# Attention phase: pacing of the deferred q/k evacuations, order of the filler projections, and naming of the output-projection PSUM tiles

A Trainium2 kernel in Tile, reviewed for correctness before it was run.

## The reference

~~~python
import math
import jax, jax.numpy as jnp
from jax import lax
import numpy as np
D_MODEL = 1024
BATCH = 1
SEQ = 512
DEPTH = 2
GRID_W = 64
D_FF = 2816
N_AB = (DEPTH + 1) // 2
N_C = DEPTH // 2
D_POOL = D_MODEL // 2
POOL_WINDOWS = (2, 4, 8, 16)
N_POOL_GROUPS = len(POOL_WINDOWS)
POOL_GROUP = D_POOL // N_POOL_GROUPS
D_SSM = D_MODEL - D_POOL
SSM_GROUP = 16
N_SSM_GROUPS = D_SSM // SSM_GROUP
SSM_STATE = 64
N_HEADS = 16
HEAD_DIM = D_MODEL // N_HEADS
D_ATTN = N_HEADS * HEAD_DIM
MAX_KH = 8
KW = 16
RMS_EPS = 1e-6
DT_MIN = 1e-3
DT_MAX = 1e-1
A_RE_MAX = -1e-4
kernel_name = 'hybrid_pool_s5_natten_macaron'
F32 = jnp.float32
def rms_norm(x, g):
    xf = x.astype(F32)
    y = xf * lax.rsqrt(jnp.mean(xf * xf, axis=-1, keepdims=True) + RMS_EPS)
    return (y * g.astype(F32)).astype(x.dtype)
def swiglu_ffn(x, w_gate, w_up, w_down):
    return (jax.nn.silu(x @ w_gate) * (x @ w_up)) @ w_down
def pool_mixer(u, w_grp, scale):
    bsz, L, _ = u.shape
    uf = u.astype(F32)
    cs = jnp.concatenate([jnp.zeros((bsz, 1, D_POOL), F32), jnp.cumsum(uf, axis=1)], axis=1)
    t = jnp.arange(L)
    outs = []
    for gi, w in enumerate(POOL_WINDOWS):
        lo = w // 2
        hi = w - 1 - lo
        start = jnp.clip(t - lo, 0, L)
        end = jnp.clip(t + hi + 1, 0, L)
        c0, c1 = gi * POOL_GROUP, (gi + 1) * POOL_GROUP
        csg = cs[:, :, c0:c1]
        cnt = (end - start).astype(F32)[None, :, None]
        outs.append((csg[:, end] - csg[:, start]) / cnt - uf[:, :, c0:c1])
    p = jnp.stack(outs, axis=2)
    y = jnp.einsum('blgc,gcd->blgd', p, w_grp.astype(F32)).reshape(bsz, L, D_POOL)
    return (y * scale.astype(F32)).astype(u.dtype)
def ssm_scan_dir(u, a_re, a_im, log_dt, b_re, b_im, c_re, c_im):
    L = u.shape[0]
    a_re = jnp.minimum(a_re.astype(F32), A_RE_MAX)
    a_im = a_im.astype(F32)
    dt = jnp.exp(log_dt.astype(F32))[:, None]
    mag = jnp.exp(a_re * dt)
    lam_re = mag * jnp.cos(a_im * dt)
    lam_im = mag * jnp.sin(a_im * dt)
    num_re = lam_re - 1.0
    num_im = lam_im
    den = a_re * a_re + a_im * a_im
    f_re = ((num_re * a_re + num_im * a_im) / den)[..., None]
    f_im = ((num_im * a_re - num_re * a_im) / den)[..., None]
    b_re = b_re.astype(F32)
    b_im = b_im.astype(F32)
    bb_re = f_re * b_re - f_im * b_im
    bb_im = f_re * b_im + f_im * b_re
    x_re = jnp.einsum('lbgh,gph->lbgp', u, bb_re)
    x_im = jnp.einsum('lbgh,gph->lbgp', u, bb_im)
    shp = (L, 1) + lam_re.shape
    l_re = jnp.broadcast_to(lam_re[None, None], shp)
    l_im = jnp.broadcast_to(lam_im[None, None], shp)
    def combine(e1, e2):
        a1r, a1i, b1r, b1i = e1
        a2r, a2i, b2r, b2i = e2
        return (a2r * a1r - a2i * a1i,
                a2r * a1i + a2i * a1r,
                a2r * b1r - a2i * b1i + b2r,
                a2r * b1i + a2i * b1r + b2i)
    _, _, s_re, s_im = lax.associative_scan(combine, (l_re, l_im, x_re, x_im), axis=0)
    return (jnp.einsum('lbgp,ghp->lbgh', s_re, c_re.astype(F32))
            - jnp.einsum('lbgp,ghp->lbgh', s_im, c_im.astype(F32)))
def s5_mixer(u, a_re, a_im, log_dt, b_re, b_im, c_re, c_im, d_skip, w_glu, b_glu):
    bsz, L, _ = u.shape
    uf = u.astype(F32)
    ug = jnp.transpose(uf.reshape(bsz, L, N_SSM_GROUPS, SSM_GROUP), (1, 0, 2, 3))
    y_f = ssm_scan_dir(ug, a_re[0], a_im[0], log_dt[0], b_re[0], b_im[0], c_re[0], c_im[0])
    y_b = jnp.flip(ssm_scan_dir(jnp.flip(ug, axis=0), a_re[1], a_im[1], log_dt[1],
                                b_re[1], b_im[1], c_re[1], c_im[1]), axis=0)
    y = jnp.transpose(y_f + y_b, (1, 0, 2, 3)).reshape(bsz, L, D_SSM) + d_skip.astype(F32) * uf
    y = jax.nn.gelu(y)
    y = y * jax.nn.sigmoid(y @ w_glu.astype(F32) + b_glu.astype(F32))
    return y.astype(u.dtype)
def neighborhood_attention(h, w_qkv, rpb, w_out):
    bsz, L, _ = h.shape
    rows = L // GRID_W
    kh = min(MAX_KH, rows)
    qkv = (h @ w_qkv).reshape(bsz, rows, GRID_W, 3, N_HEADS, HEAD_DIM)
    q = qkv[:, :, :, 0] * (HEAD_DIM ** -0.5)
    k = qkv[:, :, :, 1]
    v = qkv[:, :, :, 2]
    col = jnp.arange(GRID_W)
    col_start = jnp.clip(col - KW // 2, 0, GRID_W - KW)
    col_idx = col_start[:, None] + jnp.arange(KW)[None, :]
    col_bias_idx = col_idx - col[:, None] + (KW - 1)
    rpb_c = rpb.astype(F32)[:, :, col_bias_idx]
    def row_step(r):
        r0 = jnp.clip(r - kh // 2, 0, rows - kh)
        q_r = lax.dynamic_index_in_dim(q, r, axis=1, keepdims=False)
        k_band = lax.dynamic_slice_in_dim(k, r0, kh, axis=1)
        v_band = lax.dynamic_slice_in_dim(v, r0, kh, axis=1)
        k_nb = k_band[:, :, col_idx]
        v_nb = v_band[:, :, col_idx]
        row_bias_idx = r0 + jnp.arange(kh) - r + (MAX_KH - 1)
        bias = jnp.transpose(jnp.take(rpb_c, row_bias_idx, axis=1), (0, 2, 1, 3))
        s = jnp.einsum('bqhd,biqjhd->bhqij', q_r, k_nb).astype(F32) + bias[None]
        p = jax.nn.softmax(s.reshape(bsz, N_HEADS, GRID_W, kh * KW), axis=-1)
        p = p.reshape(bsz, N_HEADS, GRID_W, kh, KW).astype(v.dtype)
        return jnp.einsum('bhqij,biqjhd->bqhd', p, v_nb)
    o = lax.map(row_step, jnp.arange(rows))
    o = jnp.transpose(o, (1, 0, 2, 3, 4)).reshape(bsz, L, D_ATTN)
    return o @ w_out
def setup_inputs(seed: int = 0) -> dict:
    key = jax.random.key(seed)
    ks = jax.random.split(key, 24)
    nrm = jax.random.normal
    G, P, H = N_SSM_GROUPS, SSM_STATE, SSM_GROUP
    x = nrm(ks[0], (BATCH, SEQ, D_MODEL), F32)
    norm_g = 1.0 + 0.02 * nrm(ks[1], (DEPTH, 6, D_MODEL), F32)
    ffn_w_gate = nrm(ks[2], (DEPTH, 2, D_MODEL, D_FF), F32) * D_MODEL ** -0.5
    ffn_w_up = nrm(ks[3], (DEPTH, 2, D_MODEL, D_FF), F32) * D_MODEL ** -0.5
    ffn_w_down = nrm(ks[4], (DEPTH, 2, D_FF, D_MODEL), F32) * D_FF ** -0.5
    ab_w_in = nrm(ks[5], (N_AB, D_MODEL, D_POOL + D_SSM), F32) * D_MODEL ** -0.5
    pool_w = nrm(ks[6], (N_AB, N_POOL_GROUPS, POOL_GROUP, POOL_GROUP), F32) * POOL_GROUP ** -0.5
    pool_scale = 1.0 + 0.02 * nrm(ks[7], (N_AB, D_POOL), F32)
    n_idx = jnp.arange(P, dtype=F32)
    ssm_A_re = -0.5 + 0.01 * nrm(ks[8], (N_AB, 2, G, P), F32)
    ssm_A_im = math.pi * n_idx + 0.01 * nrm(ks[9], (N_AB, 2, G, P), F32)
    ssm_log_dt = jax.random.uniform(ks[10], (N_AB, 2, G), F32, math.log(DT_MIN), math.log(DT_MAX))
    ssm_B_re = nrm(ks[11], (N_AB, 2, G, P, H), F32) * (2.0 * H) ** -0.5
    ssm_B_im = nrm(ks[12], (N_AB, 2, G, P, H), F32) * (2.0 * H) ** -0.5
    ssm_C_re = nrm(ks[13], (N_AB, 2, G, H, P), F32) * (2.0 * P) ** -0.5
    ssm_C_im = nrm(ks[14], (N_AB, 2, G, H, P), F32) * (2.0 * P) ** -0.5
    ssm_D = nrm(ks[15], (N_AB, D_SSM), F32)
    ssm_w_glu = nrm(ks[16], (N_AB, D_SSM, D_SSM), F32) * D_SSM ** -0.5
    ssm_b_glu = 0.01 * nrm(ks[17], (N_AB, D_SSM), F32)
    ab_w_out = nrm(ks[18], (N_AB, D_POOL + D_SSM, D_MODEL), F32) * (D_POOL + D_SSM) ** -0.5
    na_w_qkv = nrm(ks[19], (N_C, D_MODEL, 3 * D_ATTN), F32) * D_MODEL ** -0.5
    na_rpb = 0.02 * nrm(ks[20], (N_C, N_HEADS, 2 * MAX_KH - 1, 2 * KW - 1), F32)
    na_w_out = nrm(ks[21], (N_C, D_ATTN, D_MODEL), F32) * D_ATTN ** -0.5
    return {'x': x, 'norm_g': norm_g, 'ffn_w_gate': ffn_w_gate, 'ffn_w_up': ffn_w_up,
            'ffn_w_down': ffn_w_down, 'ab_w_in': ab_w_in, 'pool_w': pool_w,
            'pool_scale': pool_scale, 'ssm_A_re': ssm_A_re, 'ssm_A_im': ssm_A_im,
            'ssm_log_dt': ssm_log_dt, 'ssm_B_re': ssm_B_re, 'ssm_B_im': ssm_B_im,
            'ssm_C_re': ssm_C_re, 'ssm_C_im': ssm_C_im, 'ssm_D': ssm_D,
            'ssm_w_glu': ssm_w_glu, 'ssm_b_glu': ssm_b_glu, 'ab_w_out': ab_w_out,
            'na_w_qkv': na_w_qkv, 'na_rpb': na_rpb, 'na_w_out': na_w_out}
def reference(x, norm_g, ffn_w_gate, ffn_w_up, ffn_w_down, ab_w_in, pool_w, pool_scale,
              ssm_A_re, ssm_A_im, ssm_log_dt, ssm_B_re, ssm_B_im, ssm_C_re, ssm_C_im,
              ssm_D, ssm_w_glu, ssm_b_glu, ab_w_out, na_w_qkv, na_rpb, na_w_out):
    h = x
    for layer in range(DEPTH):
        g = norm_g[layer]
        f = swiglu_ffn(rms_norm(h, g[0]), ffn_w_gate[layer, 0], ffn_w_up[layer, 0], ffn_w_down[layer, 0])
        h = h + 0.5 * rms_norm(f, g[1])
        hn = rms_norm(h, g[2])
        i = layer // 2
        if layer % 2 == 0:
            z = hn @ ab_w_in[i]
            ya = pool_mixer(z[..., :D_POOL], pool_w[i], pool_scale[i])
            yb = s5_mixer(z[..., D_POOL:], ssm_A_re[i], ssm_A_im[i], ssm_log_dt[i],
                          ssm_B_re[i], ssm_B_im[i], ssm_C_re[i], ssm_C_im[i],
                          ssm_D[i], ssm_w_glu[i], ssm_b_glu[i])
            m = jnp.concatenate([ya, yb], axis=-1) @ ab_w_out[i]
        else:
            m = neighborhood_attention(hn, na_w_qkv[i], na_rpb[i], na_w_out[i])
        h = h + rms_norm(m, g[3])
        f = swiglu_ffn(rms_norm(h, g[4]), ffn_w_gate[layer, 1], ffn_w_up[layer, 1], ffn_w_down[layer, 1])
        h = h + 0.5 * rms_norm(f, g[5])
    return h
_first_inputs = setup_inputs
def setup_inputs(seed=0):
    import zlib
    import numpy as np
    out = dict(_first_inputs(seed))
    spreads = {}
    factors = {'pool_scale': 34.494,
     'ssm_A_re': 200.0,
     'ssm_B_re': 23.467,
     'ssm_B_im': 23.287,
     'ssm_C_re': 22.848,
     'ssm_C_im': 23.5,
     'ssm_b_glu': 200.0,
     'na_rpb': 6.85,
     'ssm_w_glu': 3.367}
    for name, (base, spread) in spreads.items():
        noise = np.random.default_rng([zlib.crc32(name.encode()), seed]).standard_normal(out[name].shape)
        drawn = base * np.exp(spread * noise) if base else spread * noise
        out[name] = __import__('jax').numpy.asarray(drawn.astype(out[name].dtype))
    for name, factor in factors.items():
        out[name] = (out[name] * factor).astype(out[name].dtype)
    return out
_narrow_inputs = setup_inputs
def setup_inputs(seed=0):
    out = dict(_narrow_inputs(seed))
    wider = {'pool_scale': 3.43, 'ssm_A_re': 12.0, 'ssm_D': 3.33, 'ssm_b_glu': 4.45}
    for name, times in wider.items():
        mean = out[name].mean()
        out[name] = (mean + times * (out[name] - mean)).astype(out[name].dtype)
    return out
_drawn_inputs = setup_inputs
def setup_inputs(seed=0):
    import zlib
    import numpy as np
    out = dict(_drawn_inputs(seed))
    spreads = {}
    factors = {'ssm_A_re': 200.0,
     'ssm_A_im': 64.0,
     'ssm_log_dt': 40.504,
     'ssm_B_re': 24.576,
     'ssm_B_im': 24.112,
     'ssm_C_re': 24.552,
     'ssm_C_im': 24.688}
    for name, (base, spread) in spreads.items():
        noise = np.random.default_rng([zlib.crc32(name.encode()), seed]).standard_normal(out[name].shape)
        drawn = base * np.exp(spread * noise) if base else spread * noise
        out[name] = __import__('jax').numpy.asarray(drawn.astype(out[name].dtype))
    for name, factor in factors.items():
        out[name] = (out[name] * factor).astype(out[name].dtype)
    return out
~~~

## The kernel before

This version passed the check below.

Parts that the change does not touch are left out, as marked.

~~~python
from contextlib import ExitStack
from itertools import zip_longest
import concourse.bass as bass
import concourse.tile as tile
from concourse import mybir
F32 = mybir.dt.float32
F32R = mybir.dt.float32r
BF16 = mybir.dt.bfloat16
I32 = mybir.dt.int32
AF = mybir.ActivationFunctionType
ALU = mybir.AluOpType
PSUM = bass.MemoryType.PSUM
P = 128
D = 1024
KT = D // P
SEQ = 512
TT = SEQ // P
HALF = 512
NF = 22
NTAIL = 8
SSM_STEPS = (4, 4, 2, 1, 2, 2, 1, 2, 2, 1, 2, 2)
N_PLAIN = (14, 2)
SSM_UNITS = 5
HEAD_SCALE = 0.125
ROUND = 12582912.0
TWO_PI = (6.28125, 0.0019350051879882812, 3.019915981956753e-07)
SIN_C = (1.0 / 6227020800, -1.0 / 39916800, 1.0 / 362880, -1.0 / 5040, 1.0 / 120, -1.0 / 6)
COS_C = (1.0 / 20922789888000, -1.0 / 87178291200, 1.0 / 479001600, -1.0 / 3628800, 1.0 / 40320, -1.0 / 720,
         1.0 / 24, -0.5)
EPS = 1e-6
RSQRT_MAGIC = 1597463007.0
RSQRT_C = (1.0, -0.49999804, 0.37499923, -0.31405616, 0.27450607)
class Weights:
    BUFS = {"w_raw": 2, "w_u": 2}
# ... lines 35 to 48 left out
    def _load(self, tag=None):
# ... lines 50 to 52 left out
        t = pool.tile([P, n], F32, tag=tag, bufs=self.BUFS[tag], name=tag)
# ... lines 54 to 74 left out
    def sums_steps(self, z, h_engine=None):
# ... lines 76 to 85 left out
        if "s" not in z:
            z["s"] = s = self.fast.tile([P, 1024], F32, tag="w_s", bufs=1, name="w_s")
# ... lines 88 to 96 left out
    def hi(self):
# ... lines 98 to 100 left out
        hi, lo = (self.pool.tile([P, 1024], F32R, tag=t, bufs=self.n_split, name=t) for t in ("w_hi", "w_lo"))
# ... lines 102 to 144 left out
class Builder:
# ... lines 146 to 152 left out
    def bank(self, name):
        tag, bufs, n = self.psum_tags.get(name, ("ps", 8, 512))
        return self.psum.tile([P, n], F32, tag=tag, bufs=bufs, name=name)
    def new_psum(self, *halves, **tags):
        if self.psum is not None:
            self.psum.release()
        self.psum = self.tc.alloc_tile_pool(name="psum", space=PSUM, reuse_waits="tile")
# ... lines 160 to 162 left out
    def small(self, name, n=2):
        return self.base.tile([P, n], F32, tag="small_" + name, bufs=2, name=name)
# ... lines 165 to 167 left out
    def rsqrt_steps(self, v):
        V = self.nc.vector
# ... lines 170 to 186 left out
    def load_gpost(self, layer, k):
        self.gpost = self.base.tile([P, D], F32, tag="gpost", bufs=1, name="gpost")
        self.nc.sync.dma_start(self.gpost, self.ins["norm_g"][layer, k].partition_broadcast(P))
    def sumsq(self, out, src, scale, pool):
        junk = pool.tile([P, D], BF16, tag="junk", bufs=1, name="junk")
        self.nc.scalar.activation(out=junk[:, :src.shape[-1]], in_=src, func=AF.Square, scale=scale, accum_out=out)
    def chain_begin(self, pool, scale):
        self.c_pool, self.c_scale = pool, 1.0 / (32.0 * scale)
        self.c_eps = EPS / (scale * scale)
        self.fg = pool.tile([P, TT, D], F32, name="fg")
# ... lines 197 to 214 left out
    def residual(self, ts, parts=1):
        V = self.nc.vector
# ... lines 217 to 232 left out
    def pre_norm(self, pool, pair, s, gain, order):
# ... lines 234 to 237 left out
        xn = [pool.tile([P, D], F32, tag="xn", bufs=4, name="xn") for _ in range(2)]
# ... lines 239 to 244 left out
    def to_xT(self, xn, pair, gain, order, between, by_tile=False):
# ... lines 246 to 254 left out
        for b in range(KT // 2):
# ... lines 256 to 260 left out
            if b % 2 == 1:
                for kt in (2 * b - 2, 2 * b, 2 * b - 1, 2 * b + 1):
                    src = ps[kt // 2][:, kt % 2 * 256:(kt % 2 + 1) * 256]
                    if order == "mix":
                        src = src.rearrange("p (c j) -> p j c", j=8)
                    elif order == "att":
                        src = src.rearrange("p (r c) -> p c r", r=4)
                    hi, lo = (self.part(x[:, kt, :], order, pair) for x in self.xT)
                    g = self.gcol[:, gain * KT + kt:gain * KT + kt + 1]
                    nc.scalar.activation(out=hi, in_=src, func=AF.Copy, scale=g)
                    V.scalar_tensor_tensor(out=lo, in0=src, scalar=g, in1=hi.bitcast(F32),
                                           op0=ALU.mult, op1=ALU.subtract)
            if b == 1 and between:
                between()
    def part(self, x, order, pair):
# ... lines 276 to 282 left out
    k_order = (0, 2, 1, 3, 4, 6, 5, 7)
    def proj_steps(self, ps, w, order, pair=None):
        wv = [x.rearrange("p (k n) -> p k n", k=KT) for x in w]
        out = self.part(ps, order, pair)
        for i, k in enumerate(self.k_order):
            self.mm3(out, (wv[0][:, k], wv[1][:, k]), [self.part(x[:, k, :], order, pair) for x in self.xT],
                     i == 0, i == KT - 1)
            if i % 2:
                yield
    def proj(self, *args):
        for _ in self.proj_steps(*args):
            pass
    def first_proj(self, n, order, before, start=None, each=None, after=None):
        pending, free = before
        ws = [self.W.take() for _ in range(n)]
        pss = [self.bank("ps_p") for _ in range(n)]
        for pair in range(2):
            steps = [self.proj_steps(ps, w, order, pair) for ps, w in zip(pss, ws)]
            if pair == 0:
                for _ in zip_longest(*steps[:2]):
                    pass
            for i, ps in enumerate(pss):
                for _ in steps[i]:
                    pass
# ... lines 307 to 318 left out
    def split_evac(self, hi, lo, src, scale=None, later=None):
# ... lines 320 to 329 left out
        else:
            later.append(rest)
    def rows(self, ps, lhs, kt, t, w, j, start, stop):
        sl = slice(t * P, (t + 1) * P)
        self.mm3(ps, [x[:, sl] for x in lhs(kt)], [x[:, j * HALF:(j + 1) * HALF] for x in w], start, stop)
    def finish_rows(self, cp, psB, tail, kts, lhs, opened, nxt, free=lambda: None):
        nc = self.nc
        self.W.fill(self.W.n_split)
        n = 2 * len(tail)
        def product(i, t):
            w = tail[i // 2]
            self.rows(psB[t], lhs, kts[i], t, w, i % 2, not opened and i == 0, i == n - 1)
        def finish(ts, parts=1):
            for t, sl in self.residual(ts, parts):
# ... lines 344 to 347 left out
        for i in range(n):
            for t in (0, 1):
                product(i, t)
        self.post_pair(0, 1, psB)
        s = finish((0, 1))
        for i in range(n):
            product(i, 2)
        fg = self.post_tile(2, 1, psB, True)
        if nxt is None:
            fg()
# ... lines 358 to 363 left out
        if nxt is None:
            self.post_tile(3, 1, psB)
            return finish((3,), 2)
        W = self.W
# ... lines 368 to 372 left out
        fg()
        fg = self.post_tile(3, 1, psB, True)
        fg()
        W.lo(nc.gpsimd)
# ... lines 377 to 382 left out
        if ahead:
            W.fast = self.tc.alloc_tile_pool(name="fast", bufs=1, side="right")
# ... lines 385 to 389 left out
        if ahead:
            W.ahead = W.sums_steps(W.tiles[W.split][1], nc.vector)
            next(W.ahead)
        pending = self.pre_norm(cp, 1, s, nxt[0], nxt[1])
        if ahead:
            next(W.ahead)
        return pending
    b_order = list(range(NF))
    def form_product(self, ps, w, x):
        for k in range(KT // 2):
            sl = slice(k * P, (k + 1) * P)
            self.mm3(ps, [z[:, sl] for z in w], [z[:, k] for z in x], k == 0, k == KT // 2 - 1)
    def x_block(self, k, n):
        return [x[:, 4 * k:4 * k + 4, 256 * n:256 * n + 256] for x in self.xT]
    def x_sums(self, forms, tmp, gain=None):
# ... lines 405 to 407 left out
        def second(out, k):
# ... lines 409 to 411 left out
            for kt in range(4 * k, 4 * k + 4):
                nc.scalar.activation(out=out[:, kt % 4], in_=self.ps_t[kt // 2][:, kt % 2 * 256:(kt % 2 + 1) * 256],
                                     func=AF.Copy, scale=self.gcol[:, gain * KT + kt:gain * KT + kt + 1])
        def hi(n, x):
            nc.scalar.copy(forms[n][0], x)
# ... lines 417 to 456 left out
    def g_pool(self):
        pool = self.tc.alloc_tile_pool(name="g", bufs=1)
        return pool, pool.tile([P, NF, SEQ], F32, name="g")
    def ffn(self, layer, which, gain, nxt, before, ssm=None):
# ... lines 461 to 464 left out
        def start():
            z["up"] = tc.alloc_tile_pool(name="up", bufs=1)
            if ssm:
                self.W.fast = tc.alloc_tile_pool(name="fast", bufs=1)
            z["t"] = t_pool = tc.alloc_tile_pool(name="xsum", bufs=1, side="right", reuse_waits="tile")
            z["forms"] = forms = {n: [t_pool.tile([P, 4, 256], F32R, name="xsum%d_%d" % (n, i)) for i in range(2)]
# ... lines 471 to 473 left out
            tmp += [z["up"].tile([P, 1024], F32, tag="m", bufs=2, name="m").rearrange("p (a c) -> p a c", c=256)
                    for _ in range(2)]
            z["sums"] = self.x_sums(forms, tmp, None if ssm else gain)
            next(z["sums"], None)
        def finish(f, ps_g, ps_u):
            g = z["g"][1][:, f]
# ... lines 480 to 482 left out
        if ssm:
            z["g"] = self.g_first
            pss = self.first_proj(4, "nat", before)
            for f in range(n_plain):
# ... lines 487 to 490 left out
                if f >= 2:
                    pss = []
                    for _ in range(2):
                        w = self.W.take()
                        pss.append(self.bank("ps_gu"))
                        self.proj(pss[-1], w, "nat")
                        self.W.done(fill=f < n_plain - 2)
                        if f >= n_plain - 2:
                            next(z["sums"], None)
                finish(f, *(pss[2 * f:2 * f + 2] if f < 2 else pss))
                for _ in range(SSM_STEPS[f] if f < n_plain - 2 else 0):
                    next(ssm, None)
        else:
            def begin():
                z["g"] = self.g_pool()
                start()
            pss = self.first_proj(4, "nat", before, begin, after=lambda i: next(z["sums"], None))
            late += [(f, *pss[2 * f:2 * f + 2]) for f in range(2)]
        (g_pool, graw), up_pool, t_pool, forms = (z[k] for k in ("g", "up", "t", "forms"))
# ... lines 510 to 525 left out
        for f in range(n_plain, NF, 2):
            for up in range(2):
                last = f + up == NF - 1
                m1, m26, m57, m34 = (self.bank("ps_gu") for _ in range(4))
                m = up_pool.tile([P, 1024], F32, tag="m", bufs=2, name="m")
                a11, a12 = halves(self.W.take())
# ... lines 532 to 534 left out
                self.W.done()
                while late:
                    finish(*late.pop(0))
                s3, s2 = halves(self.W.take())
                self.form_product(m26[:, 256:], s2, forms[2])
                if not (last and not ssm):
                    sums_a(m, m26)
                self.form_product(m57[:, 256:], s3, forms[3])
                self.W.done(fill=not last)
                s1, a22 = halves(self.W.take())
                self.form_product(m57[:, :256], s1, forms[1])
                if not (last and not ssm):
                    sums_b(m, m57)
                self.form_product(m34[:, 256:], a22, forms[4])
                self.W.done(fill=not last)
                s4, _ = halves(self.W.take())
                self.form_product(m34[:, :256], s4, self.x_block(1, 1))
                self.W.done(fill=not last)
                if not last:
                    last_sums(f, up, m, m34)
        t_pool.release()
        self.W.fast.release()
        self.W.fast = None
        if ssm:
            self.new_psum(("ps_A", "ps_t"), ("ps_B", "ps_m", "ps_k", "ps_p"))
            self.xT_pool.release()
        r_pools = {n: tc.alloc_tile_pool(name="gT%d" % n, bufs=1, side="right", reuse_waits="tile")
                   for n in ((8, 2) if ssm else (2, 8))}
        parts, ahead = {}, []
        def split_g(n):
            for _ in range(n):
                if not ahead:
                    return
                f = ahead.pop(0)
                bufs = 2 if (2 * NF - len(ahead) - 1) % 10 < 2 else 8
                g = r_pools[bufs].tile([P, 2, SEQ], F32R, tag="g", bufs=bufs, name="gT")
                hi, lo = parts[f] = [g[:, i] for i in range(2)]
# ... lines 572 to 588 left out
        if ssm:
            free_pool = tc.alloc_tile_pool(name="free", bufs=1, side="right", reuse_waits="tile")
            free = [free_pool.tile([P, n], F32, name="free%d" % i) for i, n in enumerate((4608, 4608, 2048))]
            beside = self.ssm_tables(range(SSM_UNITS, self.N_UNIT), free)
        psA = [self.bank("ps_A") for _ in range(TT)]
        for i in range(NF // 2):
            w = self.W.take()
            for j in range(2):
                f = 2 * i + j
                if j:
                    next(beside, None)
                for t in range(TT):
                    self.rows(psA[t], parts.get, f, t, w, j, f == 0, f == NF - 1)
                split_g(2 if ssm and f < 3 else 1)
            self.W.done()
        for _ in beside:
            pass
        if ssm:
            beside = self.ssm_turns(free)
        psB = [self.bank("ps_B") for _ in range(TT)]
        n_out = NF - NTAIL
        tail = []
        for i in range(NF // 2):
            w = self.W.take()
            if i >= n_out // 2:
                tail.append(w)
                continue
            for j in range(2):
                next(beside, None)
                for t in range(TT):
                    self.rows(psB[t], parts.get, order[2 * i + j], t, w, j, i == 0 and j == 0, False)
                split_g(1)
            self.W.done()
# ... lines 622 to 625 left out
        if ssm:
            free_pool.release()
            self.new_xT()
        cp = tc.alloc_tile_pool(name="chain", bufs=1)
        self.chain_begin(cp, 0.5)
        for pair in range(2):
            self.post_pair(pair, 0, psA)
        pending = self.finish_rows(cp, psB, tail, order[n_out:], parts.get, True, nxt,
                                   lambda: [p.release() for p in list(r_pools.values())[::-1]])
        return pending, cp.release
    KEY0 = (0, 64, 192, 320)
    NKEY = (192, 256, 256, 192)
    CHUNKS = (((0, 64, 0, 64), (64, 128, 1, 0)), ((0, 128, 1, 0), (128, 128, 2, 0)),
              ((0, 128, 2, 0), (128, 128, 3, 0)), ((0, 128, 3, 0), (128, 64, 0, 0)))
    def attention(self, nxt, before):
        tc, nc, V = self.tc, self.nc, self.nc.vector
        ins = self.ins
        q, k, bias, later, spread, z = {}, {}, {}, [], [], {}
        def run_later():
            now = later[:]
            del later[:]
            for f in now:
                f()
        def run_spread():
            if spread and next(spread[0][1], 0) == 0:
                spread.pop(0)
        def load_bias(u):
            if u < 64:
                n = self.NKEY[u % 4]
                bias[u] = z["ap"].tile([P, 256], F32, tag="bias", bufs=4, name="bias")[:, :n]
                nc.sync.dma_start(bias[u], ins["att_bias"][u // 4, :, u % 4, :n])
        own_other = lambda a: (slice(64 * a, 64 * a + 64), slice(64 - 64 * a, 128 - 64 * a))
        def evac_q(hp, ps):
            q[hp] = [z["ap"].tile([P, SEQ], F32R, tag="q%d" % a, bufs=2, name="q%d" % a) for a in range(2)]
            for a, x in enumerate(q[hp]):
                own, other = own_other(a)
                lo = []
                self.split_evac(x[own], x[other], ps[own], HEAD_SCALE, lo)
                yield
                lo[0]()
        def evac_k(hp, ps):
            hi = [z["ap"].tile([P, SEQ], F32R, tag="k%d" % a, bufs=2, name="k%d" % a) for a in range(2)]
            lo = [z["ap"].tile([P, SEQ], F32R, tag="k_lo", bufs=2, name="k_lo"), z["k_lo"][:, hp % 2]]
            k[hp] = list(zip(hi, lo))
            for a, x in enumerate(k[hp]):
                own, other = own_other(a)
                rest = []
                self.split_evac(x[0][own], x[1][own], ps[own], None, rest)
                yield
                rest[0]()
                nc.scalar.copy(x[0][other], x[0][own].bitcast(F32))
                nc.gpsimd.tensor_copy(x[1][other], x[1][own].bitcast(F32))
        def start():
            for x in self.xT_all:
                V.tensor_copy(x[:, :, SEQ:], x[:, :, :64].bitcast(F32))
            z["op"] = tc.alloc_tile_pool(name="oT", bufs=1)
            z["oT"] = [z["op"].tile([P, KT, SEQ], F32R, name=n) for n in ("oT_hi", "oT_lo")]
            z["ap"] = tc.alloc_tile_pool(name="attn", bufs=1)
            z["k_lo"] = self.base.tile([P, 2, SEQ], F32R, tag="gpost", bufs=1, name="k_lo")
            for u in range(4):
                load_bias(u)
        def evac_first(i, ps):
            if i % 2:
                list(evac_k(i // 2, ps))
            else:
                list(evac_q(i // 2, ps))
        self.first_proj(4, "att", before, start, evac_first, lambda i: self.W.fill(0 if i == 2 else 4))
        op, ap, oT = (z[n] for n in ("op", "ap", "oT"))
        vt = ap.tile([P, TT, 16, 2, 64], F32R, name="v")
        pt = [ap.tile([P, 8, P], F32R, name="pt" + n) for n in ("_hi", "_lo")]
# ... lines 696 to 701 left out
        def v_steps(c):
            pv = [self.bank("ps_f") for _ in range(2)]
            for i in range(2):
                w = self.W.take()
                for j in range(4):
                    kt = 4 * i + j
                    for s in range(4):
                        o = s % 2 * 256
                        self.mm3(pv[s // 2][:, o:o + 256], [keys(x[:, kt, :], s) for x in self.xT_all],
                                 [x[:, j * 256:(j + 1) * 256] for x in w], kt == 0 and s % 2 == 0,
                                 kt == KT - 1 and s % 2 == 1)
                    if kt < KT - 1:
                        yield
                if i == 0:
                    self.W.done()
            for b, ps in enumerate(pv):
                hi, lo = (vt[:, 2 * b:2 * b + 2, 4 * c:4 * c + 4, i] for i in range(2))
                self.split_evac(hi, lo, ps.rearrange("p (s h d) -> p s h d", s=2, h=4), None, later)
            self.W.done()
            yield
        self.W.lo_engine = nc.gpsimd
        for _ in v_steps(0):
            pass
        self.new_psum(ps_f=3, ps_qk=2, ps_pt=2, ps_o=1)
        def qk_steps(hp):
            for evac in (evac_q, evac_k):
                w = self.W.take()
                ps = self.bank("ps_f")
                yield from self.proj_steps(ps, w, "att")
                spread.append((hp, evac(hp, ps)))
                next(spread[-1][1])
                self.W.done()
        a_tail = []
        psA = {}
        def out_steps(tokens, kts):
            for kt in kts:
                if kt // 2 == len(a_tail):
                    a_tail.append(self.W.take())
                for t in tokens:
                    if t not in psA:
                        psA[t] = self.bank("ps_f" if t < 3 else "ps_qk")
                    self.rows(psA[t], lambda i: [x[:, i, :] for x in oT], kt, t, a_tail[kt // 2], kt % 2,
                              kt == 0, kt == KT - 1)
                    yield
        def fillers():
            for c in self.FILL:
                yield from v_steps(c[1]) if c[0] == "v" else qk_steps(c[1])
            yield from out_steps((0, 1), (0, 1))
            yield from out_steps((2,), (0, 1))
            yield from out_steps((0, 1, 2), range(2, KT - 1))
        st = {}
        def scores(u):
            hp, a, t = u // 8, u // 4 % 2, u % 4
            n = self.NKEY[t]
            ps = self.bank("ps_qk")
            while u % 8 == 0 and spread and spread[0][0] <= hp:
                run_spread()
            for i, x in enumerate(k[hp][a]):
                nc.tensor.matmul(ps[:, :n], q[hp][a][:, t * P:(t + 1) * P], x[:, self.KEY0[t]:self.KEY0[t] + n],
                                 start=i == 0, stop=i == 1)
            p = ap.tile([P, 256], F32, tag="p", bufs=4, name="p")
            m, s = self.small("att_m", 1), self.small("att_s", 1)
            V.tensor_tensor_reduce(out=p[:, :n], in0=ps[:, :n], in1=bias.pop(u), scale=-1.0,
                                   scalar=3e38, op0=ALU.add, op1=ALU.min, accum_out=m)
            nc.scalar.activation(out=p[:, :n], in_=p[:, :n], func=AF.Exp, scale=-1.0, bias=m, accum_out=s)
            st[u] = p, s
            load_bias(u + 4)
        def normalize(u):
            p, s = st[u]
            r = self.small("att_r", 1)
            V.reciprocal(out=r, in_=s)
            n = self.NKEY[u % 4]
            V.tensor_scalar(out=p[:, :n], in0=p[:, :n], scalar1=r, scalar2=None, op0=ALU.mult)
        def transpose(u):
            p, _ = st.pop(u)
            ps = self.bank("ps_pt")
            t = u % 4
            ch = self.CHUNKS[t]
            for c, (o, n, _, _) in enumerate(ch):
                nc.tensor.transpose(ps[:n, c * P:(c + 1) * P], p[:, o:o + n], self.ident)
            if ch[0][1] == ch[1][1]:
                self.split_evac(*(x[:, 2 * t:2 * t + 2] for x in pt),
                                ps[:, :256].rearrange("p (c n) -> p c n", c=2), None, later)
            else:
                for c, (_, n, _, r) in enumerate(ch):
                    self.split_evac(*(x[r:r + n, 2 * t + c] for x in pt), ps[:n, c * P:(c + 1) * P], None, later)
        def values(u):
            hp, a, t = u // 8, u // 4 % 2, u % 4
            if t == 1:
                o = st["o"] = self.bank("ps_o")
            elif t == 3:
                o = st.pop("o")
            else:
                return
            head = vt[:, :, 2 * hp + a].rearrange("p s i d -> p s (i d)")
            def product(s, *chunks):
                n = len(chunks) * P
                at = chunks[0] // 2 * P
                for i, x in enumerate(pt):
                    nc.tensor.matmul(o[:, at:at + n], head[:, s],
                                     x[:, chunks[0]:chunks[-1] + 1].rearrange("p c n -> p (c n)"),
                                     start=s == 1 and i == 0, stop=chunks[-1] == 7 and i == 1)
            if t == 1:
                product(1, 1, 2)
# ... lines 806 to 809 left out
            product(0, 7)
            hi, lo = (x[64 * a:64 * a + 64, hp, :].rearrange("p (r c) -> p r c", r=8) for x in oT)
            by_row = lambda x: x.rearrange("p (c r) -> p r c", r=8)
            w = ap.tile([P, SEQ], F32, tag="o", bufs=1, name="o_sum")[64 * a:64 * a + 64]
            w = w.rearrange("p (r c) -> p r c", r=8)
            nc.scalar.copy(w, by_row(o[64:]))
            def rest():
                V.tensor_tensor(out=w, in0=by_row(o[:64]), in1=w, op=ALU.add)
                self.split_evac(hi, lo, w, None, later)
            later.append(rest)
        n_units, lag, fill, credit = 64, 3, fillers(), 0.0
        for slot in range(n_units + lag + 2):
# ... lines 822 to 831 left out
            credit += self.FILL_RATE
            while credit >= 1.0:
                next(fill, None)
                credit -= 1.0
        for _ in fill:
            pass
        while later:
            run_later()
        self.load_gpost(1, 3)
        self.W.lo_engine = V
        ap.release()
        cp = tc.alloc_tile_pool(name="chain", bufs=1)
        self.chain_begin(cp, 1.0)
        for kt in range(KT):
            for _ in out_steps((3,), (kt,)):
                pass
            if kt == 1:
                for _ in out_steps((0, 1, 2), (KT - 1,)):
                    pass
                self.post_pair(0, 0, psA)
            if kt % 2:
                self.W.done(fill=kt < KT - 1)
        self.post_pair(1, 0, psA)
        self.new_psum()
        psB = [self.bank("ps_B") for _ in range(TT)]
        tail = [self.W.take() for _ in range(4)]
        pending = self.finish_rows(cp, psB, tail, range(KT), lambda i: [x[:, i, :] for x in oT], False, nxt)
        return pending, lambda: (cp.release(), op.release())
    FILL_RATE = 1.35
    FILL = (("v", 1), ("q", 2), ("q", 3), ("v", 2), ("q", 4), ("q", 5), ("q", 6), ("v", 3), ("q", 7))
    N_UNIT = 8
    def ssm_dram(self):
        tile_ = lambda shape, name: self.dram.tile(shape, F32, name=name)
        self.m_dram = tile_([P, 8, 1024], "m_dram")
        self.g_dram = tile_([P, 8, 1024], "g_dram")
        self.i_dram = tile_([P, 32, P], "i_dram")
        self.l_dram = tile_([8, 8, 1024], "l_dram")
        self.k_dram = tile_([8, P, 240], "k_dram")
        self.kept_dram = [tile_([P, 1024], "kept_bb"), tile_([P, 576], "kept_lp")]
        self.e_dram = tile_([P, 4, 1024], "e_dram")
        self.z_dram = tile_([SEQ, SEQ], "z_dram")
        self.y_dram = tile_([SEQ, SEQ], "y_dram")
    def by_chunk(self, rows):
        return rows.rearrange("(g h) (j c) -> (h j) g c", h=16, j=8)
    def ssm_exp(self, x, scratch):
        V = self.nc.vector
        xc, k, r, q, s = (scratch[:, i] for i in range(5))
        s = s.bitcast(I32)
        V.tensor_scalar(out=xc, in0=x, scalar1=-87.0, scalar2=88.0, op0=ALU.max, op1=ALU.min)
        V.tensor_scalar(out=k, in0=xc, scalar1=1.4426950408889634, scalar2=ROUND, op0=ALU.mult, op1=ALU.add)
        V.tensor_scalar(out=k, in0=k, scalar1=-ROUND, scalar2=None, op0=ALU.add)
        V.tensor_scalar(out=s, in0=k, scalar1=127.0, scalar2=8388608.0, op0=ALU.add, op1=ALU.mult)
        V.scalar_tensor_tensor(out=r, in0=k, scalar=-0.693359375, in1=xc, op0=ALU.mult, op1=ALU.add)
        V.scalar_tensor_tensor(out=r, in0=k, scalar=2.12194440e-4, in1=r, op0=ALU.mult, op1=ALU.add)
# ... lines 886 to 891 left out
    def ssm_reduce(self, out, z, t):
        V = self.nc.vector
        V.tensor_scalar(out=t, in0=z, scalar1=0.15915494309189535, scalar2=ROUND, op0=ALU.mult, op1=ALU.add)
        V.tensor_scalar(out=t, in0=t, scalar1=-ROUND, scalar2=None, op0=ALU.add)
        for i, c in enumerate(TWO_PI):
            V.scalar_tensor_tensor(out=out, in0=t, scalar=-c, in1=out if i else z, op0=ALU.mult, op1=ALU.add)
    def cmul(self, out, x, y, tmp):
# ... lines 899 to 905 left out
    def ssm_scalars(self):
        nc, V = self.nc, self.nc.vector
        self.ssm_small = self.g_first[0].tile([P, 17, 32], F32, name="ssm_small")
        pool = self.tc.alloc_tile_pool(name="ssm_scalars", bufs=1, side="right")
        free = pool.tile([P, 2016], F32, name="ssm_scratch")
# ... lines 911 to 917 left out
        yield
        s, q = yield from self.ssm_exp(par[:, 2], e1)
        stt(out=dt, in0=q, scalar=1.0, in1=s, op0=ALU.add, op1=ALU.mult)
        ts(out=are, in0=par[:, 0], scalar1=-1e-4, scalar2=None, op0=ALU.min)
# ... lines 922 to 928 left out
        yield
        s, q = yield from self.ssm_exp(x, e2)
        tt(out=em1, in0=q, in1=s, op=ALU.mult)
        stt(out=em1, in0=s, scalar=-1.0, in1=em1, op0=ALU.add, op1=ALU.add)
# ... lines 933 to 968 left out
    def carve(self, regions, **shapes):
        at, out = 0, []
        regions = [(r, r.shape[-1]) for r in regions]
        for name, shape in shapes.items():
            n = 1
            for s in shape:
                n *= s
            while at + n > regions[0][1]:
                regions.pop(0)
                at = 0
            dims = " ".join("abcde"[:len(shape)])
            v = regions[0][0][:, at:at + n].rearrange("p (%s) -> p %s" % (dims, dims),
                                                      **dict(zip("abcde", shape)))
            out.append(v)
            at += n
        return out
    def ssm_tables(self, units, regions):
# ... lines 986 to 1006 left out
        else:
# ... lines 1008 to 1035 left out
            yield
            ps = self.bank("ps_m")
            for c in range(4):
                nc.tensor.transpose(ps[:, c * P:(c + 1) * P], fl[:, c // 2, c % 2 * P:(c % 2 + 1) * P], self.ident)
# ... lines 1040 to 1082 left out
        def lags(u):
            ps = []
            for d in range(2):
                ps.append(self.bank("ps_k"))
                for n in range(4):
                    nc.tensor.matmul(ps[d][32 * n:32 * n + 32, :144], bp[:, 16 * d + 2 * u + n // 2],
# ... lines 1089 to 1092 left out
            nc.scalar.copy(kf[u % 2][:, 112:P], ps[1][:, P:144])
            later.append((u, ps[0]))
        def lag_zero(u, ps):
            k0 = kf[u % 2][:, 112:P]
# ... lines 1097 to 1101 left out
        for u in list(units) + [None]:
            if u is not None:
                table_g(u)
            if later:
                lag_zero(*later.pop())
            yield
            if u != units[0]:
                last = units[-1] if u is None else u - 1
                lags(last)
            if u is not None:
                pack(u)
# ... lines 1113 to 1116 left out
            yield
        lag_zero(*later.pop())
    def ssm_first(self):
        yield from self.ssm_scalars()
        pool = self.tc.alloc_tile_pool(name="ssm_tab", bufs=1)
        yield from self.ssm_tables(range(SSM_UNITS), [pool.tile([P, 11264], F32, name="ssm_tab")])
# ... lines 1123 to 1157 left out
    POOL_W = (2, 4, 8, 16)
    def mixer(self, nxt, before):
# ... lines 1160 to 1165 left out
        def load(*names):
            for kind, ct in names:
# ... lines 1168 to 1172 left out
                t = con[ct, kind] = sp.tile(shape, F32, tag=tag, bufs=3, name="c" + kind)
                flat = " ".join("abcde"[:len(shape) - 1])
                nc.sync.dma_start(t.rearrange("p %s -> p (%s)" % (flat, flat)),
                                  src if kind == "e" else src.rearrange("p u x -> p (u x)"))
        def start():
            nonlocal yp, y, yhl, sp, us, edge
            yp = tc.alloc_tile_pool(name="mix_y", bufs=1)
            y = yp.tile([P, 4, SEQ], F32, name="y")
            yhl = [yp.tile([P, 4, SEQ], F32R, name=n) for n in ("y_hi", "y_lo")]
            sp = tc.alloc_tile_pool(name="mix", bufs=1)
            edge = sp.tile([P, 4, 16], F32, name="edge")
            G.dma_start(edge, ins["pool_edge"].partition_broadcast(P))
            us = sp.tile([P, 32, 64], F32, name="us")
            load("m0", "e0")
        def chunk_rows(ct, ps):
            zt = sp.tile([P, SEQ], F32, tag="yt", bufs=2, name="zt")
# ... lines 1189 to 1201 left out
        def inject(ct):
            m = con.pop((ct, "m"))
            x = con[ct, "x"] = self.bank("ps_x")
            for n in range(4):
                for d in range(2):
# ... lines 1207 to 1212 left out
        def decay(ct):
            rho = con[ct, "rho"] = sp.tile([P, 2, 4, 64], F32, tag="rho", bufs=2, name="rho")
# ... lines 1215 to 1218 left out
        def scan(ct):
            e = con.pop((ct, "e"))
            x = con.pop((ct, "x")).rearrange("p (i t) -> p i t", i=2)
            t1, t2 = (sp.tile([P, 2, SEQ], F32, tag=n, bufs=1, name=n) for n in ("t1", "t2"))
            s = con[ct, "s"] = sp.tile([P, 8, 2, 64], F32, tag="s", bufs=2, name="s")
# ... lines 1224 to 1228 left out
            V.tensor_tensor(out=t1[:, 1], in0=t1[:, 1], in1=t2[:, 0], op=ALU.subtract)
            r = con.pop((ct, "rho")).rearrange("p d n c -> p (d n c)")
            for way in (slice(0, 256), slice(511, 255, -1)):
                for i in range(2):
# ... lines 1233 to 1244 left out
        def permute(ct):
            inner = con.pop((ct, "i")).rearrange("p g (j h) -> p g j h", j=8)
            con[ct, "p"] = [sp.tile([P, 4, P], F32, tag="yt", bufs=2, name="perm") for _ in range(2)]
            for k, z in enumerate(con[ct, "p"]):
                nc.scalar.copy(z.rearrange("p g (h j) -> p g j h", j=8), inner[:, 4 * k:4 * k + 4])
        def output(ct):
            if (ct, "i") in con:
                permute(ct)
            g, inner, s = (con.pop((ct, n)) for n in "gps")
            ps = self.bank("ps_y")
            for n in range(8):
# ... lines 1256 to 1266 left out
            yt = sp.tile([P, SEQ], F32, tag="yt", bufs=2, name="yt")
# ... lines 1268 to 1276 left out
        def pool_tile(i):
# ... lines 1278 to 1281 left out
            z, s = (sp.tile([P, SEQ + 2 * pad], F32, tag="pz%d" % k, bufs=1, name="pz") for k in range(2))
            p = sp.tile([P, SEQ], F32, tag="pp", bufs=2, name="pp")
# ... lines 1284 to 1401 left out
        for d in range(4):
            s = sp.tile([P, SEQ], F32, tag="yt", bufs=2, name="sg")
# ... lines 1404 to 1413 left out
        cp = tc.alloc_tile_pool(name="chain", bufs=1)
# ... lines 1415 to 1450 left out
    def build(self):
        tc, nc = self.tc, self.nc
        with ExitStack() as ctx:
            self.base = ctx.enter_context(tc.tile_pool(name="base", bufs=1))
            self.dram = ctx.enter_context(tc.tile_pool(name="dram", bufs=1, space=bass.MemoryType.DRAM))
            self.rho8 = self.base.tile([P, 32], F32, name="rho8")
# ... lines 1457 to 1459 left out
            self.wpool = ctx.enter_context(tc.tile_pool(name="wpool", bufs=1, side="right"))
            self.ident = self.base.tile([P, P], F32, name="ident")
            self.gcol = self.base.tile([P, 12 * KT], F32, name="gcol")
            self.mix_small = [self.base.tile([P, *n], F32, name="mix_" + k)
                              for k, *n in (("scol", 4), ("bcol", 4))]
            self.h = self.base.tile([P, TT, D], F32, name="h")
# ... lines 1466 to 1471 left out
    def new_xT(self, extra=64, **side):
        self.xT_pool = self.tc.alloc_tile_pool(name="xT", bufs=1, reuse_waits="tile", **side)
        self.xT_all = [self.xT_pool.tile([P, KT, SEQ + extra], F32R, name=n) for n in ("xT_hi", "xT_lo")]
        self.xT = [x[:, :, :SEQ] for x in self.xT_all]
    def first_norm(self, gain, order):
        nc = self.nc
        self.g_first = self.g_pool()
        cp = self.W.fast = self.tc.alloc_tile_pool(name="chain0", bufs=1)
# ... lines 1480 to 1506 left out
        for t in range(2):
            xn.append(cp.tile([P, D], F32, tag="xn", bufs=4, name="xn"))
# ... lines 1509 to 1540 left out
def lay_out(inputs):
# ... lines 1542 to 1574 left out
    return {
# ... lines 1576 to 1580 left out
        "eye16": np.tile(np.eye(16, dtype=np.float32), (8, 1)),
# ... lines 1582 to 1600 left out
def kernel(**inputs):
# ... lines 1602 to 1606 left out
    for name, a in lay_out(inputs).items():
        arrays[f"in_{name}_dram"] = a = _np.ascontiguousarray(a)
        ins[name] = nc.dram_tensor(f"in_{name}_dram", a.shape, mybir.dt.from_np(a.dtype), kind="ExternalInput").ap()
    out = nc.dram_tensor("out_0_dram", (SEQ, D), F32, kind="ExternalOutput").ap()
# ... lines 1611 to 1615 left out
~~~

## The change

The change smooths the neighbourhood-attention pipeline. Each q or k projection now starts its evacuation in the same filler step as its last matmuls. At a head-pair boundary, when a single evacuation is left in the queue, only the half of it that the next head reads is forced. The head-pair 2 projection is issued before the second value block, and the four output-projection accumulators are taken in rotated order, so that PE work and evacuations overlap better.

~~~diff
--- before.py
+++ after.py
@@ -646,10 +646,12 @@
             del later[:]
             for f in now:
                 f()
         def run_spread():
-            if spread and next(spread[0][1], 0) == 0:
-                spread.pop(0)
+            if spread:
+                spread[0][2] += 1
+                if next(spread[0][1], 0) == 0:
+                    spread.pop(0)
         def load_bias(u):
             if u < 64:
                 n = self.NKEY[u % 4]
                 bias[u] = z["ap"].tile([P, 256], F32, tag="bias", bufs=4, name="bias")[:, :n]
@@ -726,12 +728,15 @@
         def qk_steps(hp):
             for evac in (evac_q, evac_k):
                 w = self.W.take()
                 ps = self.bank("ps_f")
-                yield from self.proj_steps(ps, w, "att")
-                spread.append((hp, evac(hp, ps)))
+                for i, _ in enumerate(self.proj_steps(ps, w, "att")):
+                    if i < KT // 2 - 1:
+                        yield
+                spread.append([hp, evac(hp, ps), 0])
                 next(spread[-1][1])
                 self.W.done()
+                yield
         a_tail = []
         psA = {}
         def out_steps(tokens, kts):
             for kt in kts:
@@ -753,9 +758,9 @@
         def scores(u):
             hp, a, t = u // 8, u // 4 % 2, u % 4
             n = self.NKEY[t]
             ps = self.bank("ps_qk")
-            while u % 8 == 0 and spread and spread[0][0] <= hp:
+            while u % 4 == 0 and spread and spread[0][0] <= hp and (a or len(spread) > 1 or spread[0][2] == 0):
                 run_spread()
             for i, x in enumerate(k[hp][a]):
                 nc.tensor.matmul(ps[:, :n], q[hp][a][:, t * P:(t + 1) * P], x[:, self.KEY0[t]:self.KEY0[t] + n],
                                  start=i == 0, stop=i == 1)
@@ -852,14 +857,15 @@
             if kt % 2:
                 self.W.done(fill=kt < KT - 1)
         self.post_pair(1, 0, psA)
         self.new_psum()
-        psB = [self.bank("ps_B") for _ in range(TT)]
+        last, *psB = [self.bank("ps_B") for _ in range(TT)]
+        psB.append(last)
         tail = [self.W.take() for _ in range(4)]
         pending = self.finish_rows(cp, psB, tail, range(KT), lambda i: [x[:, i, :] for x in oT], False, nxt)
         return pending, lambda: (cp.release(), op.release())
     FILL_RATE = 1.35
-    FILL = (("v", 1), ("q", 2), ("q", 3), ("v", 2), ("q", 4), ("q", 5), ("q", 6), ("v", 3), ("q", 7))
+    FILL = (("q", 2), ("v", 1), ("q", 3), ("v", 2), ("q", 4), ("q", 5), ("q", 6), ("v", 3), ("q", 7))
     N_UNIT = 8
     def ssm_dram(self):
         tile_ = lambda shape, name: self.dram.tile(shape, F32, name=name)
         self.m_dram = tile_([P, 8, 1024], "m_dram")
~~~

## The check

The check is the build for the chip, then a run in the instruction-level simulator with its race detector on. The run must end, and the outputs must be finite and agree with the reference within bounds. The ways it can end:

A. it passes
B. a data race: two accesses to the same memory (SBUF, PSUM or DRAM) that nothing orders, a PSUM bank conflict among them
C. a semaphore race: a wait that different increments can meet, or an increment or clear that is not ordered with a wait and can change what the wait sees
D. deadlock or hang: instructions wait on each other for ever, whether the build finds the cycle, the simulator stops, or the run times out
E. NaN or inf turns up in an output or on the way
F. wrong values: finite, but they differ from the reference by more than the check allows
G. a read of memory that was never written or still holds another tile's data, or an access out of bounds
H. the build refuses the kernel: no space, an operand or instruction that the hardware rules do not allow, or a check of the builder such as low-precision accumulation
I. the chip stops the program with an error

## The review, before the run

**Generator protocol.** `evac_q` and `evac_k` each take three `next` calls. The first, in `qk_steps`, writes hi for a=0. The second writes lo for a=0 (for k also both copies into `other`) and hi for a=1. The third writes lo for a=1 and ends. A yield gives `None`, so `next(..., 0) == 0` is true only at the end. Counter 1 therefore means head a=0 is complete, and the pop comes at counter 2.

**Forced flush in `scores`.**
- At a=0 with [q, k] queued, `len(spread) > 1` drains q completely. Then `spread[0][2] == 0` runs k once, which completes k[hp][0].
- If k heads the queue and the next pair's q is behind it, k is drained fully.
- At a=1, every entry with pair ≤ hp is drained.
- Each pass advances a generator, so the loop ends. No score reads a half-written operand.

**Step counts.** `proj_steps` yields four times. The new loop yields on i = 0, 1, 2 and once after `W.done()`, so a pair still takes 8 steps, as does a `v` block. At 1.35 steps per slot, k of pairs 2 to 7 is queued in slots 5, 17, 29, 35, 41 and 53. The deadlines are 16, 24, 32, 40, 48 and 56, so `k[hp]` always exists in time. v1 ends at step 16 (slot 11), before pair 2's values.

**Rotating tiles.** q2 is queued in slot 2, while scores(3..7) still have to read pair 0. Tags q0, q1, k0 and k1 have two buffers, held by pairs 0 and 1. The write of q[2][0] therefore waits for scores(3), and that of q[2][1] for scores(7). Tile may move those ready scores forward. Their chain (`ps_qk`, bias, p, transpose, `ps_pt`) contains nothing from pair 2.

**`ps_f`.** The tag has three banks: q2, k2 and v1's first. v1's second bank waits for q2's last lo, hence for scores(7). This is a stall and not a cycle.

**The fixed half buffer, least trusted.** `z["k_lo"][:, hp % 2]` is one tile indexed by hand, so pair 2 writes the half that pair 0's head 1 reads in scores(4..7). Here trace order matters.
- With one `run_spread` per slot, q2 advances in slots 3 and 4. k2 is queued at the end of slot 5 and advances in slots 6 and 7.
- The slot-7 call writes the shared half. If it follows `scores(7)`, it is an ordinary write-after-read and is safe.
- If it comes before `scores(7)`, or if two calls run per slot, scores(7) would depend on that lo write. The lo needs the hi in k[2][1], whose slot is released only by scores(7). That is a cycle found at build.
- The slot loop's body is not shown. Scores first, or a call less often than every slot, both leave it safe.
- Later pairs have room: pair 3's k comes in slot 17 against a last use at 15, and pair 4's in 29 against 23.

**Weight order.** `W.take()` is sequential, so swapping `("q", 2)` and `("v", 1)` is right only if the weight stream is also built from `FILL`. That code is not shown. Both kinds consume two weight tiles, so a mismatch would give finite wrong values. A class-level table of tagged tuples suggests a shared source.

**Weight slots.** The take/done sequence per item is unchanged; only the yield after `done` has moved.

**`psB`.** The list is `[b1, b2, b3, b0]`: four distinct tiles, written and read through the same index in `finish_rows`. Slots are given at first write and the "ps" tag has eight, so the rotation is harmless. Start and stop flags are unchanged. The Trainium skill's page "PSUM — Partial Sum Buffer" says a first matmul clears bits over its whole bank, and each accumulator has its own bank.

**Numerics, space and bounds.** No arithmetic, shape, dtype or allocation size changes. There is no new uninitialised read.

Chances: A 0.64, B 0.02, C 0.01, D 0.19, E 0.01, F 0.09, G 0.02, H 0.02, I 0.00.

Forecast: A.

## The result

The version deadlocked.

~~~text
DeadlockException: Deadlock detected!
Tile q1_13367 (needed by I-13394, InstActivation from kernel.py::325) is waiting for a slot of tag 'q1' (without tag= or offset=, a tile's tag is its name) of pool 'attn' (bufs=2); all of that tag's slots are held by q1_13051, q1_13128.
Tile bias_13444 (needed by I-13445, InstDMACopy from kernel.py::658) is waiting for a slot of tag 'bias' (without tag= or offset=, a tile's tag is its name) of pool 'attn' (bufs=4); all of that tag's slots are held by bias_13333, bias_13352, bias_13391, bias_13419.
If the tiles on a line above must be live at the same time, raise bufs= for their tag or give some of them another tag.
  line 1617, in kernel: with tile.TileContext(nc) as tc:
~~~

## The repair

A later version passed the same check. Against the failing version:

~~~diff
--- before.py
+++ after.py
@@ -858,19 +858,19 @@
                 self.W.done(fill=kt < KT - 1)
         self.post_pair(1, 0, psA)
         self.new_psum()
         last, *psB = [self.bank("ps_B") for _ in range(TT)]
         psB.append(last)
         tail = [self.W.take() for _ in range(4)]
         pending = self.finish_rows(cp, psB, tail, range(KT), lambda i: [x[:, i, :] for x in oT], False, nxt)
         return pending, lambda: (cp.release(), op.release())
     FILL_RATE = 1.35
-    FILL = (("q", 2), ("v", 1), ("q", 3), ("v", 2), ("q", 4), ("q", 5), ("q", 6), ("v", 3), ("q", 7))
+    FILL = (("v", 1), ("q", 2), ("q", 3), ("v", 2), ("q", 4), ("q", 5), ("q", 6), ("v", 3), ("q", 7))
     N_UNIT = 8
     def ssm_dram(self):
         tile_ = lambda shape, name: self.dram.tile(shape, F32, name=name)
         self.m_dram = tile_([P, 8, 1024], "m_dram")
         self.g_dram = tile_([P, 8, 1024], "g_dram")
         self.i_dram = tile_([P, 32, P], "i_dram")
         self.l_dram = tile_([8, 8, 1024], "l_dram")
         self.k_dram = tile_([8, P, 240], "k_dram")
         self.kept_dram = [tile_([P, 1024], "kept_bb"), tile_([P, 576], "kept_lp")]
~~~

## Why

The fault is the new order in `FILL`: `("q", 2)` now comes before `("v", 1)`. This brings pair 2's q evacuation into slots 2 to 4, before pair 0's second head (slots 4 to 7) has been scored. Tags `q0` and `q1` have `bufs=2`, already held by pairs 0 and 1.

**When q of pair 2 is written.** Credit grows by 1.35 per slot, so 1, 2, 4, 5, 6 and 8 filler steps have run by the ends of slots 0 to 5.
- With `("q", 2)` first, step 4 ends the q projection in slot 2. The first `next` creates both q tiles and writes hi for a=0.
- The second `next`, in slot 3, runs the a=0 lo and then writes hi for a=1 into the new `q1` tile.
- The third, in slot 4, runs the a=1 lo.

**Matching the message.**
- `start` loads biases 0 to 3, and `scores(u)` loads bias u+4.
- Tile `q1_13367` is numbered between bias_13352 and bias_13391, so by the count above those are bias 6 (from `scores(2)`) and bias 7 (from `scores(3)`).
- The holders are then biases 5, 6, 7 and 8, and the waiter bias_13444 is bias 9, loaded in `scores(5)`.
- I-13394 follows bias_13391 almost at once, which fits the slot-3 `run_spread` coming right after `scores(3)`.
- Bias 4 is free and bias 5 is not, so the `tensor_tensor_reduce` of `scores(4)` was scheduled and that of `scores(5)` was not.

**Order in the code, then the cycle.** The waiter, I-13394, stands in slot 3. The last reader of the holder, pair 0's `q1`, is the matmul of `scores(7)`, four slots later.
- I-13394 needs that slot.
- The `scores(7)` matmul needs a `ps_qk` bank. There are two, and the one it would take is freed by the reduce of `scores(5)`.
- That reduce comes in code order after pair 2's a=1 lo from slot 4, which depends on I-13394.

The a=0 write of slot 2 is also ahead of its last reader, `scores(3)`. That matmul needs the bank freed by the reduce of `scores(1)`, which precedes the write, so that wait can clear; the message lists no waiting `q0` tile. The bias line is a consequence.

**The repair.** It changes one line: `("v", 1)` returns to the front. v1 takes steps 1 to 8, and q2's evacuation begins at step 12, in slot 8. Its a=1 hi falls in slot 9, after `scores(7)` in code order, so the holder's last reader now precedes the waiter. This cures the cause and does not merely silence the check. Both orders put 16 steps before `("q", 3)`, so later pairs keep their slots.

The counter in `spread`, the new gate in `scores`, the moved yield in `qk_steps` and the rotation of `psB` all stay in the passing version. Together they pass with the old order; none was run alone. Whether `("q", 2)` first would deadlock under the old pacing is not run; there the a=1 hi would fall one slot later, still before `scores(7)`.

**Not settled.** The exact link that held the reduce of `scores(5)` is inferred. The message lists no waiting `ps_qk` tile, so TensorE may have stopped before it reached the matmul of `scores(7)`. The bodies of `split_evac` and of the slot loop are left out. The lo may block it on VectorE. Exp of `scores(4)`, queued behind I-13394 on ScalarE, may block it through a normalization. The message shows that Tile did not get past this point, but not by what rule.

## On a chip

The build raised the exception, so no program reached a chip. If the instructions were issued in this order with the wait on the old `q1` tile kept, the chip should hang too, because the Trainium skill's page "TensorE: Matmul & The Clock Gate" says that ScalarE and VectorE queues are strict FIFO. This rests on that page and on the inferred cycle; it is not run.

## The review in hindsight

The review had the decisive facts. It wrote that the write "of q[2][1] for scores(7)" waits, and that "q2 advances in slots 3 and 4". It closed the point with "Tile may move those ready scores forward. Their chain (`ps_qk`, bias, p, transpose, `ps_pt`) contains nothing from pair 2."

That step looked at operands, tiles and banks. It took its own assumption that Tile may reorder as a promise, and did not ask what else those scores share with pair 2's evacuation: VectorE and ScalarE.

Placing waiter and holder in code order would have shown the risk. The a=1 hi is in slot 3 and its lo in slot 4, while `new_psum(ps_f=3, ps_qk=2, ps_pt=2, ps_o=1)` lets the score matmuls run only two ahead of their reductions. Matmul 7 thus needs the reduction of `scores(5)`, which is traced after the blocked lo. The same assumption lies under "This is a stall and not a cycle" for `ps_f`.

The review put least trust in the shared `k_lo` half. The message names `q1` and is consistent with scores coming first in the slot, the case it had called safe. It gave D 0.19 and chose A.

## What to carry to other kernels

When work is moved earlier in a software pipeline, find for every tile it writes the trip in which the old holder of that slot is last read, and compare it with the trip of the new write. If the write comes first in code order, follow the reader's chain through its banks and through each engine it shares with the blocked write and that write's dependants. Do not count on the scheduler to move the reader forward. Moving the producer behind the last read was enough here.
